# A change to a kernel

A Trainium2 kernel in Tile. Each change is traced through the code before it is run; then its result is given, and at the end why.

## The inputs

From the reference program:

~~~python
D_MODEL = 1024
BATCH = 1
SEQ = 256
DEPTH = 2
GRID_W = 64
CTX_LEN = 256
HEAD_DIM = 64
N_BRANCH = 4
BRANCH_W = 256
MLA_HEADS = 4
MLA_NOPE = 64
MLA_ROPE = 32
MLA_V = 64
MLA_Q_RANK = 256
MLA_KV_RANK = 256
ML_HEADS = 4
ML_HEAD_DIM = 64
ML_CHUNK = 128
WG_HEADS = 4
WG_KV_HEADS = 2
WINDOW = 128
Q_BLOCK = 128
FN_GROUPS = 4
FN_GROUP_W = 64
D_FF = 2816
ROPE_BASE = 10000.0
EPS = 1e-6
IN_SPLITS = (MLA_Q_RANK, MLA_KV_RANK, MLA_ROPE,
             ML_HEADS * ML_HEAD_DIM, ML_HEADS * ML_HEAD_DIM, ML_HEADS * ML_HEAD_DIM, ML_HEADS * ML_HEAD_DIM, 4 * ML_HEADS,
             WG_HEADS * HEAD_DIM, WG_KV_HEADS * HEAD_DIM, WG_KV_HEADS * HEAD_DIM,
             FN_GROUPS * FN_GROUP_W)
D_IN = sum(IN_SPLITS)
kernel_name = "hybrid_dit_mla_mlstm_swa_fnet"
_drawn_inputs = setup_inputs
def setup_inputs(seed: int = 0) -> dict:
    key = jax.random.key(seed)
    ks = jax.random.split(key, 32)
    f32 = jnp.float32
    L, D = DEPTH, D_MODEL
    def nrm(k, shape, scale=1.0):
        return jax.random.normal(k, shape, f32) * scale
    def gain(k, shape):
        return 1.0 + nrm(k, shape, 0.05)
    f_bias = jnp.linspace(3.0, 6.0, ML_HEADS, dtype=f32)
    b_ml_gates = jnp.concatenate([
        nrm(ks[14], (L, ML_HEADS), 0.1),
        f_bias + nrm(ks[15], (L, ML_HEADS), 0.1),
        nrm(ks[16], (L, ML_HEADS), 0.1),
        f_bias + nrm(ks[17], (L, ML_HEADS), 0.1)], axis=-1)
    return {
        "x": nrm(ks[0], (BATCH, SEQ, D)),
        "c": nrm(ks[1], (BATCH, D)),
        "ctx": nrm(ks[2], (BATCH, CTX_LEN, D)),
        "c_ctx": nrm(ks[3], (D,)),
        "w_mod": nrm(ks[4], (L, D, 6 * D), 0.5 * D ** -0.5),
        "b_mod": nrm(ks[5], (L, 6 * D), 0.02),
        "g_pre_mix": gain(ks[6], (L, D)),
        "g_post_mix": gain(ks[7], (L, D)),
        "g_pre_ffn": gain(ks[8], (L, D)),
        "g_post_ffn": gain(ks[9], (L, D)),
        "w_in": nrm(ks[10], (L, D, D_IN), D ** -0.5),
        "g_qa": gain(ks[11], (L, MLA_Q_RANK)),
        "w_uq": nrm(ks[12], (L, MLA_Q_RANK, MLA_HEADS * (MLA_NOPE + MLA_ROPE)), MLA_Q_RANK ** -0.5),
        "g_kva": gain(ks[13], (L, MLA_KV_RANK)),
        "w_ukv": nrm(ks[18], (L, MLA_KV_RANK, MLA_HEADS * (MLA_NOPE + MLA_V)), MLA_KV_RANK ** -0.5),
        "w_ml_conv": nrm(ks[19], (L, 3, 2 * ML_HEADS * ML_HEAD_DIM), 3 ** -0.5),
        "b_ml_gates": b_ml_gates,
        "wg_sink": nrm(ks[20], (L, WG_HEADS), 0.5),
        "w_gate": nrm(ks[21], (L, N_BRANCH, D, D), D ** -0.5),
        "b_gate": nrm(ks[22], (L, N_BRANCH, D), 0.02),
        "w_branch": nrm(ks[23], (L, N_BRANCH, BRANCH_W, D), BRANCH_W ** -0.5),
        "w_out": nrm(ks[24], (L, D, D), D ** -0.5),
        "w_up": nrm(ks[25], (L, D, 2 * D_FF), D ** -0.5),
        "w_ffn_conv": nrm(ks[26], (L, 3, D_FF), 3 ** -0.5),
        "b_ffn_conv": nrm(ks[27], (L, D_FF), 0.02),
        "w_down": nrm(ks[28], (L, D_FF, D), D_FF ** -0.5),
    }
def setup_inputs(seed=0):
    import zlib
    import numpy as np
    out = dict(_drawn_inputs(seed))
    spreads = {}
    factors = {'g_post_ffn': 2.732,
     'g_qa': 8.0,
     'g_kva': 8.0,
     'wg_sink': 8.0,
     'b_gate': 8.0,
     'b_ffn_conv': 7.67}
    for name, (base, spread) in spreads.items():
        noise = np.random.default_rng([zlib.crc32(name.encode()), seed]).standard_normal(out[name].shape)
        drawn = base * np.exp(spread * noise) if base else spread * noise
        out[name] = jnp.asarray(drawn.astype(out[name].dtype))
    for name, factor in factors.items():
        out[name] = (out[name] * factor).astype(out[name].dtype)
    return out
~~~

## The kernel

This version passes the check below. Parts that the changes do not touch are left out, as marked.

~~~python
from contextlib import ExitStack, nullcontext
from itertools import chain
import numpy as np
import concourse.bass as bass
import concourse.tile as tile
from concourse import mybir
from concourse._compat import with_exitstack
F32 = mybir.dt.float32
F32R = mybir.dt.float32r
BF16 = mybir.dt.bfloat16
I32 = mybir.dt.int32
AF = mybir.ActivationFunctionType
ALU = mybir.AluOpType
AX = mybir.AxisListType
D = 1024
KT = D // 128
SEQ = 256
CTX = 256
T = CTX + SEQ
NT = T // 128
L = 2
D_FF = 2816
NF = D_FF // 128
GRID_W = 64
EPS = 1e-6
BIG = 1e30
MLA_SCALE = 96.0 ** -0.5
WG_SCALE = 0.125
V_BMOD, V_GPRE, V_GPOST, V_GPREF, V_GPOSTF = 0, 48, 56, 64, 72
V_GQA, V_GKVA, V_MLCONV, V_BGATE = 80, 82, 84, 96
V_FCONV, V_FB, V_MLB, V_SINK, V_N = 128, 194, 216, 232, 236
C_ID, C_ONE, C_DFT, C_CC, C_CS = 0, 128, 256, 768, 896
C_WCOS, C_WSIN, C_MCOS, C_MSIN = 1024, 1280, 1536, 1792
C_TU, C_TL, C_K = 2048, 2176, 2304
C_MASK, C_N = 2304, 2816
WMAX = 1024
FG = (8, 7, 7)
NA, NB = 432, 256
KA, KB = 2, 4
AHEAD = 2
LOOK = 2
HOLD = (1, 3)
def constants():
# ... lines 44 to 49 left out
    dft = np.concatenate([np.cos(ang)[:, 0:129], np.sin(ang)[:, 1:128]], 1) / 16
    c[:, C_DFT:C_DFT + 512] = dft.reshape(2, 128, 256).transpose(1, 0, 2).reshape(128, 512)
    m = np.arange(64)
    ang = 2 * np.pi * ((m[:, None] * m[None, :]) % 64) / 64
# ... lines 54 to 58 left out
    def tables(nf):
        inv = (np.float32(10000.0) ** (-np.arange(nf, dtype=np.float32) / np.float32(nf))).astype(np.float32)
        cos, sin = [], []
        for pos in (row, col):
            a = (inv[:, None] * pos[None, :]).astype(np.float32)
            cos += [np.cos(a.astype(np.float64))] * 2
            sin += [-np.sin(a.astype(np.float64)), np.sin(a.astype(np.float64))]
        return np.concatenate(cos), np.concatenate(sin)
# ... lines 67 to 80 left out
def fm(a):
    return np.swapaxes(a.reshape(a.shape[:-1] + (-1, 128)), -1, -2)
def tiles_fm(w):
    l, k, m = w.shape
    return w.reshape(l, k // 128, 128, m // 128, 128).transpose(0, 3, 2, 1, 4).reshape(l, m // 128, 128, -1)
def pack(x, c, ctx, c_ctx, w_mod, b_mod, g_pre_mix, g_post_mix, g_pre_ffn, g_post_ffn,
         w_in, g_qa, w_uq, g_kva, w_ukv, w_ml_conv, b_ml_gates, wg_sink,
         w_gate, b_gate, w_branch, w_out, w_up, w_ffn_conv, b_ffn_conv, w_down):
    A = {}
    A["x"] = np.concatenate([ctx[0], x[0]], 0).T.reshape(KT, 128, T).transpose(1, 0, 2)
    A["c"] = np.stack([fm(c[0]), fm(c_ctx)], -1).reshape(128, 16)
    A["consts"] = constants()
    w = w_mod.reshape(L, KT, 128, 48, 4, 32)
    w = np.concatenate([w[:, :, :, a:b] for a, b in [(i + j, i + j + 2) for i in (0, 2, 4, 6) for j in (0, 8)] + [(16, 48)]], 3).reshape(L, KT, 128, 6, 8, 4, 32)
    A["wmod"] = w.transpose(0, 3, 1, 2, 5, 4, 6).reshape(L, 6, KT, 128, 1024)
    gates = np.concatenate([b_ml_gates[:, 0:4], b_ml_gates[:, 8:12], b_ml_gates[:, 4:8], b_ml_gates[:, 12:16]], 1)
    A["vecs"] = np.concatenate([
        fm(b_mod), fm(g_pre_mix), fm(g_post_mix), fm(g_pre_ffn), fm(g_post_ffn), fm(g_qa), fm(g_kva),
        fm(w_ml_conv).transpose(0, 2, 1, 3).reshape(L, 128, 12),
        fm(b_gate).transpose(0, 2, 1, 3).reshape(L, 128, 32),
        fm(w_ffn_conv).transpose(0, 2, 1, 3).reshape(L, 128, 3 * NF), fm(b_ffn_conv),
        np.broadcast_to(gates[:, None], (L, 128, 16)), np.broadcast_to(wg_sink[:, None], (L, 128, 4))], 2)
    assert A["vecs"].shape[2] == V_N
    o = np.cumsum([0, 256, 256, 32, 256, 256, 256, 256, 16, 256, 128, 128, 256])
    seg = [w_in[:, :, o[i]:o[i + 1]] for i in range(12)]
    wq = seg[8]
    fmc = np.concatenate([seg[0], seg[1], seg[3], seg[4], seg[6],
                          wq[:, :, 0:64], wq[:, :, 128:192], wq[:, :, 64:128], wq[:, :, 192:256], seg[9]], 2)
    A["win"] = tiles_fm(fmc)
    g = seg[7]
    g = np.concatenate([g[:, :, 0:4], g[:, :, 8:12], g[:, :, 4:8], g[:, :, 12:16]], 2)
    for n, t in (("wta", np.concatenate([seg[5], seg[10], g, seg[2]], 2)), ("wtb", seg[11])):
        A[n] = t.reshape(L, KT, 128, -1).transpose(0, 2, 1, 3).reshape(L, 128, -1)
    q = w_uq.reshape(L, 2, 128, 4, 96)
    zz = np.zeros((L, 2, 128, 32), w_uq.dtype)
    heads = []
    for h in range(4):
        nope, rope = q[:, :, :, h, :64], q[:, :, :, h, 64:]
        heads.append(np.concatenate([nope, rope, zz] if h % 2 == 0 else [rope, zz, nope], 3))
    A["wuq"] = np.stack(heads, 1).transpose(0, 3, 1, 2, 4).reshape(L, 128, 1024)
    kv = w_ukv.reshape(L, 2, 128, 4, 128)
    A["wukv"] = np.concatenate([kv[..., :64].reshape(L, 2, 128, 256), kv[..., 64:].reshape(L, 2, 128, 256)], 3) \
        .transpose(0, 2, 1, 3).reshape(L, 128, 1024)
    A["wgate"] = tiles_fm(w_gate.transpose(0, 2, 1, 3).reshape(L, D, 4 * D))
    A["wbr"] = w_branch.reshape(L, 4, 2, 128, 2, 512).transpose(0, 1, 4, 3, 2, 5).reshape(L, 4, 2, 128, 1024)
    A["wout"] = tiles_fm(w_out)
    up = tiles_fm(w_up).reshape(L, 2, NF, 128, 1024)
    A["wup"] = up.transpose(0, 2, 1, 3, 4)
    A["wdn"] = tiles_fm(w_down)
    return {k: np.ascontiguousarray(v) for k, v in A.items()}
class Net:
    def __init__(self, ctx, tc, A, dbg=None):
        self.tc, self.nc, self.A, self.dbg = tc, tc.nc, A, dbg
        pool = lambda n, **k: ctx.enter_context(tc.tile_pool(name=n, **k))
        self.cp = pool("cp", bufs=1)
        self.wp = pool("wp", bufs=3)
        self.up = pool("up", bufs=16)
        self.hp = pool("hp", bufs=16)
        self.tp = pool("tp", bufs=6)
        self.sp = pool("sp", bufs=3)
        self.dp = pool("dp", bufs=2, space=bass.MemoryType.DRAM)
        self.ps = pool("ps", bufs=4, space=bass.MemoryType.PSUM)
        self.n = 0
    def nm(self, s):
        self.n += 1
        return f"{s}_{self.n}"
    def u(self, shape, dt=F32):
        return self.up.tile([128] + list(shape), dt, tag="u", name=self.nm("u"))
    def t2(self, shape, dt=F32, tag="t2", bufs=None):
        tag = {"kwg": "kr", "P": "pp", "PT": "pp", "ytm": "pp", "dg": "pp", "yt": "pp", "cv": "pp"}.get(tag, tag)
        bufs = {"t2": 8, "rs": 2, "kr": 2, "pp": 5, "tg": 2}[tag]
        return self.tp.tile([128] + list(shape), dt, tag=tag, name=self.nm(tag), bufs=bufs)
    def sm(self, shape, tag, dt=F32, bufs=3):
        return self.sp.tile([128] + list(shape), dt, tag=tag, name=self.nm(tag), bufs=bufs)
    def pg(self, shape):
        return self.ps.tile([128] + list(shape), F32, tag="g", name=self.nm("pg"), bufs=3)
    def pa(self, shape):
        return self.ps.tile([128] + list(shape), F32, tag="a", name=self.nm("pa"), bufs=5)
    def pf(self, shape):
        self.turn = not getattr(self, "turn", False)
        return self.pa(shape) if self.turn else self.pg(shape)
    def weights(self, src, cols, ahead=False, pool=False, dve=False):
        return self.parts(self.staged(src, cols), cols, ahead, pool, dve)
    def staged(self, src, cols):
        st = self.wp.tile([128, WMAX], F32, tag="st", name=self.nm("st"))
        self.nc.sync.dma_start(out=st[:, :cols], in_=src)
        return st
    def parts(self, st, cols, ahead=False, pool=False, dve=False):
        nc = self.nc
        if ahead:
            hi, lo = self.u([WMAX], F32R), self.u([WMAX], F32R)
        else:
            hi = self.wp.tile([128, WMAX], F32R, tag="wh", name=self.nm("wh"))
            lo = self.wp.tile([128, WMAX], F32R, tag="wl", name=self.nm("wl"))
        held = self.held > 0
        self.held -= 1
        with self.tc.issue_after(self.act) if held else nullcontext():
            nc.scalar.copy(hi[:, :cols], st[:, :cols])
        with self.tc.issue_after(self.res) if held else nullcontext():
            (nc.gpsimd if (ahead or held or pool) and not dve else nc.vector).tensor_tensor(lo[:, :cols], st[:, :cols], hi.bitcast(F32)[:, :cols], op=ALU.subtract)
        return hi, lo
    def stream(self, srcs):
        first = [self.staged(*s) for s in srcs[:LOOK + 1]]
        yield
        got = [self.parts(t, n) for t, (_, n) in zip(first, srcs)]
        yield
        for i in range(len(srcs)):
            while len(got) < min(i + 1 + LOOK, len(srcs)):
                got.append(self.weights(*srcs[len(got)]))
            yield got[i]
    def mm3_steps(self, out, pairs, n=None):
        mm = self.nc.tensor.matmul
        n = n or len(pairs)
        for i, (ah, al, bh, bl) in enumerate(pairs):
            mm(out, ah, bh, start=i == 0, stop=False)
            mm(out, ah, bl, start=False, stop=False)
            mm(out, al, bh, start=False, stop=i == n - 1)
            yield 3 * bh.shape[-1]
    def mm3(self, out, pairs):
        for _ in self.mm3_steps(out, pairs):
            pass
    def gemm_steps(self, out, w, x, cols, k0=0, m=128, ms=128, off=0):
        wh, wl = w
        pairs = []
        for k, (xh, xl) in enumerate(x):
            s = slice(off + (k0 + k) * ms, off + (k0 + k) * ms + m)
            pairs.append((wh[:, s], wl[:, s], xh[:, cols], xl[:, cols]))
        return self.mm3_steps(out, pairs)
    def gemm(self, *args, **kw):
        for _ in self.gemm_steps(*args, **kw):
            pass
    def fill(self, us):
        self.owed = min(self.owed, 0) + us * 2400
        while self.owed > 0 and self.fillers:
            try:
                self.owed -= next(self.fillers[0])
            except StopIteration:
                self.fillers.pop(0)
    def finish(self, f):
        while f in self.fillers:
            self.fill(1)
        self.owed = 0
    def gemm_tm(self, outs, x, ws, n, kg):
        steps = []
        for tt, out in outs:
            cols = slice(tt * 128, tt * 128 + 128)
            pairs = []
            for k, (xh, xl) in enumerate(x):
                s = slice((k % kg) * n, (k % kg) * n + n)
                pairs.append((k // kg, s, xh[:, cols], xl[:, cols]))
            steps.append(self.mm3_steps(out, ((xh, xl, ws[i][0][:, s], ws[i][1][:, s]) for i, s, xh, xl in pairs), len(pairs)))
        return zip(*steps, strict=True)
    def split(self, hi, lo, src, scale=None):
        nc = self.nc
        if scale is None:
            nc.scalar.copy(hi, src)
            nc.vector.tensor_tensor(lo, src, hi.bitcast(F32), op=ALU.subtract)
        else:
            nc.scalar.activation(hi, src, AF.Copy, scale=scale)
            nc.vector.scalar_tensor_tensor(lo, src, scale, hi.bitcast(F32), op0=ALU.mult, op1=ALU.subtract)
    def stack_q(self, dst, src, cols):
        nc = self.nc
        for i in range(2):
            own, oth = slice(64 * i, 64 * i + 64), slice(64 - 64 * i, 128 - 64 * i)
            nc.scalar.copy(dst[own, i, cols], src[own, cols])
            nc.vector.tensor_tensor(dst[oth, i, cols], src[own, cols], dst.bitcast(F32)[own, i, cols], op=ALU.subtract)
    def stack_k(self, hi, lo, src, cols):
        nc = self.nc
        for i in range(2):
            own, oth = slice(64 * i, 64 * i + 64), slice(64 - 64 * i, 128 - 64 * i)
            nc.scalar.copy(hi[own, i, cols], src[own, cols])
            nc.scalar.copy(hi[oth, i, cols], src[own, cols])
            nc.vector.tensor_tensor(lo[own, cols], src[own, cols], hi.bitcast(F32)[own, i, cols], op=ALU.subtract)
    def rsqrt(self, v):
        nc = self.nc
        stt, tt, ts = nc.vector.scalar_tensor_tensor, nc.vector.tensor_tensor, nc.vector.tensor_scalar
        y, s, nh, a, e, t, z, b, r = (self.sm([16], f"n{i}", bufs=3 if i == 8 else 1)[:v.shape[0], :v.shape[-1]] for i in range(9))
        ts(y.bitcast(I32), v.bitcast(I32), -0.5, float(0x5f3759df), op0=ALU.mult, op1=ALU.add)
        tt(a, y, y, op=ALU.mult)
        ts(s, y, 0.375, None, op0=ALU.mult)
        tt(e, a, v, op=ALU.mult)
# ... lines 262 to 264 left out
        tt(a, z, z, op=ALU.mult)
        tt(b, a, nh, op=ALU.mult)
        stt(r, b, 1.5, z, op0=ALU.add, op1=ALU.mult)
        return r
    def spread(self, r):
        n = r.shape[-1]
        ps = self.pa([T])
        for j in range(n):
            self.nc.tensor.transpose(ps[:, j * 128:j * 128 + 128], r[:, j:j + 1].to_broadcast([128, 128]), self.ident)
        return ps[:, :n * 128]
    def sums(self, out, parts, n):
        prev = None
        for j in range(n):
            for i, p in enumerate(parts):
                ins = self.nc.tensor.matmul(out[:, j:j + 1], p[:, j * 128:j * 128 + 128], self.one[:, 0:1], start=i == 0, stop=i == len(parts) - 1)
                if i == 0:
                    self.chain(ins, prev)
            prev = (ins.ins if hasattr(ins, "ins") else ins).name
    def squares(self, tiles, cols):
        nc = self.nc
        w = cols.stop - cols.start
        part = []
        for i in range(0, len(tiles), 2):
            a, b = self.t2([w]), self.t2([w])
            nc.scalar.activation(a, tiles[i][:, cols], AF.Square)
            nc.scalar.activation(b, tiles[i + 1][:, cols], AF.Square)
            nc.vector.tensor_tensor(a, a, b, op=ALU.add)
            part.append(a)
        return part
    def rstd(self, tiles, cols, room):
        n = (cols.stop - cols.start) // 128
        part = self.squares(tiles, cols)
        room(0)
        ps = self.pa([NT])
        self.sums(ps, part, n)
        room(1)
        v = self.sm([16], "nv", bufs=1)[:, :n]
        self.nc.vector.tensor_scalar(v, ps[:, :n], 1.0 / (128 * len(tiles)), EPS, op0=ALU.mult, op1=ALU.add)
        return self.spread(self.rsqrt(v))
    def new_pair(self):
        return tuple(self.hp.tile([128, T], F32R, tag="h", name=self.nm(n)) for n in ("hh", "hl"))
    def new_h(self):
        return [self.new_pair() for _ in range(KT)]
    def modulate(self, h, m, segs, r, Am, Bm, vector=False):
        for _ in self.modulate_steps(h, m, segs, r, Am, Bm, vector):
            pass
# ... lines 311 to 325 left out
    def post_tile(self, src, m, segs, G, more):
# ... lines 327 to 329 left out
        new = [self.t2([T]) for _ in range(3 if more else 1)]
# ... lines 331 to 342 left out
        else:
            self.last3 = [t[:, oc] for t in new]
            if oc.stop == T:
                self.act = getattr(act, "ins", act)
                self.held = 3
    def post_sums(self, parts, first):
        for i, p in parts:
            o = self.s12[32 * i - 32:32 * i] if i else self.s0
            self.nc.tensor.matmul(o[:, :p.shape[-1]], self.one[:, :o.shape[0]], p, start=first, stop=not first)
    def post_runs(self, segs):
        self.s0, self.s12 = self.pa([T]), self.pa([T])
        self.post_sums(enumerate([t[:, self.span(segs)] for t in self.run3]), True)
    def fold(self, ps, w):
        p = ps.shape[0]
        tr = self.t2([w])[:p]
        self.nc.vector.transpose(tr, ps[:, :w])
        return tr.rearrange("p (j r) -> p j r", r=32)[:, :, 0]
    def unfold(self, r, o):
        J = r.shape[-1]
        self.nc.vector.transpose(o.rearrange("p (j r) -> p j r", r=32), r.unsqueeze(2).to_broadcast([128, J, 32]))
    def post_end(self, segs, more):
# ... lines 364 to 367 left out
        J = w // 32
# ... lines 369 to 371 left out
        parts = list(enumerate(self.last3))
# ... lines 373 to 398 left out
    def closing(self, ws, product, segs, G, more):
        self.rb, self.rx = (self.t2([T], tag="rs") for _ in range(2))
        for i, seg in enumerate(segs):
# ... lines 402 to 404 left out
            for m, w in ws:
                ps = self.pg([T])
                for k, _ in enumerate(product(ps, m, w, cs)):
                    if i:
# ... lines 409 to 413 left out
                        count += 1
                    if len(segs) == 1 and m == KT - 1 and k == 5:
                        self.post_runs([seg])
                self.post_tile(ps if product.direct else self.acc[:, m], m, [seg], G, more)
                if i and m == KT - 2:
                    for j in range(KT):
                        self.scale(j, early)
        if len(segs) > 1:
            for j in range(4):
                self.residual(j, early)
    def scale(self, m, segs):
        acc = self.acc[:, m, self.span(segs)]
        ins = self.nc.gpsimd.tensor_tensor(acc, acc, self.rb[:, self.span(segs)], op=ALU.mult)
        if m == KT - 1:
            self.res = getattr(ins, "ins", ins)
    def residual(self, m, segs, dve=False):
        x = self.xcols(m, self.span(segs))
        (self.nc.gpsimd if m == 0 and not dve else self.nc.vector).tensor_tensor(x, x, self.acc[:, m, self.span(segs)], op=ALU.add)
    def in_order(self):
        return self.tc.manual_schedule(engines={mybir.EngineType.DVE})
    def span(self, segs):
        return slice(segs[0][0].start, segs[-1][0].stop)
    def xcols(self, m, oc):
        return self.x[m][:, oc.start - self.xc0:oc.stop - self.xc0]
    def streams(self, c0):
        return [(slice(s, s + 256), 1 if s == 0 else 0) for s in (0, 256) if s >= c0]
    def load_x(self, c0, queue=None):
        nc = self.nc
        self.x, self.xt, self.xc0 = [], [], c0
        n = 2 * T // (T - c0)
        for m in range(0, KT, n):
            t = self.u([n, T - c0])
            (queue or nc.gpsimd).dma_start(out=t, in_=self.xd[:, m:m + n, c0:])
            self.xt.append(t)
            self.x += [t[:, i] for i in range(n)]
    def spill(self, m, c0, c1, queue=None):
        n = 2 * T // (T - c0)
        if m % n == n - 1:
            (queue or self.nc.gpsimd).dma_start(out=self.xd[:, m - n + 1:m + 1, c1:], in_=self.xt[m // n][:, :, c1 - c0:])
    def start(self):
        nc, A = self.nc, self.A
        self.k = self.cp.tile([128, C_K], F32, tag="k", name="k")
        self.vec = [self.cp.tile([128, V_N], F32, tag=f"vec{l}", name=f"vec{l}") for l in range(L)]
        cin = self.cp.tile([128, 16], F32, tag="cin", name="cin")
        self.xms = self.cp.tile([128, T // 32], F32, tag="xms", name="xms")
        self.cs = self.cp.tile([128, KT, 32], F32, tag="cs", name="cs")
# ... lines 460 to 466 left out
        self.col = self.cp.tile([128, 2, 32], F32, tag="col", name="col")
# ... lines 468 to 472 left out
    def start2(self):
        nc, A = self.nc, self.A
# ... lines 475 to 479 left out
        self.sel = self.cp.tile([128, 8], F32R, tag="sel", name="sel")
        nc.gpsimd.memset(self.sel.bitcast(F32), 0.0)
        for i in range(3):
            nc.vector.tensor_copy(self.sel[32 * i:32 * i + 8], self.ident[0:8, 0:8])
        self.idb = self.cp.tile([128, 128], BF16, tag="idb", name="idb")
        self.masks = self.cp.tile([128, 4, 128], BF16, tag="masks", name="masks")
        nc.vector.tensor_copy(self.idb, self.ident)
        nc.vector.tensor_copy(self.masks, wm.rearrange("p (a b) -> p a b", a=4))
    def kc(self, o, n, p=slice(0, 128)):
        return self.k[p, o:o + n]
    def mod_rounds(self, l, rounds, queue, vector=(), parts=1):
        nc = self.nc
        if rounds[0] == 0:
            self.mods[l] = self.cp.tile([128, 48, 2], F32, tag=f"mod{l}", name=f"mod{l}")
        mods = self.mods[l]
        todo = [(r, q, k) for r in rounds for q in range(parts) for k in range(KT)]
        loaded = []
        n = 256 // parts
        def load():
            if todo:
                r, q, k = todo.pop(0)
                st = self.u([4, n])
                queue.dma_start(out=st, in_=self.A["wmod"][l, r, k].rearrange("p (g n) -> p g n", g=4)[:, :, n * q:n * q + n])
                loaded.append((r, q, k, st))
        def steps():
            b = self.vec[l][:, V_BMOD:V_BMOD + 48].unsqueeze(2).to_broadcast([128, 48, 2])
            while loaded or todo:
                if not loaded:
                    load()
                r, q, k, st = loaded.pop(0)
                if r in vector:
                    if k == 0:
                        sums = [self.u([4, 256]) for _ in range(2 if l < L - 1 or r < 2 else 1)]
                    for i, t in enumerate(sums):
                        if k == 0:
                            nc.vector.tensor_scalar(t, st, self.cs[:, k, i:i + 1], None, op0=ALU.mult)
                        else:
                            nc.vector.scalar_tensor_tensor(t, st, self.cs[:, k, i:i + 1], t, op0=ALU.mult, op1=ALU.add)
                    if k == KT - 1:
                        yield 1
                        ps = self.pa([256])
                        for i, t in enumerate(sums):
                            for g in range(4):
                                nc.tensor.matmul(ps[32 * g:32 * g + 32], self.col[:, i], t[:, g], start=i == 0, stop=i == len(sums) - 1)
                else:
                    if k == 0:
                        ps = self.pa([n])
                    for g in range(4):
                        nc.tensor.matmul(ps[32 * g:32 * g + 32], self.cs[:, k], st[:, g], start=k == 0, stop=k == KT - 1)
                if k == KT - 1:
                    tr = self.t2([n], tag="kr")
                    nc.vector.transpose(tr, ps)
                    src = tr.rearrange("p (t c) -> p t c", c=32)[:, :, 0:2]
                    if r < 2:
                        a = 2 // parts
                        src = src.rearrange("p (a s m) t -> p a s m t", a=a, s=2)
                        for i in range(2):
                            o = slice(8 * i + 4 * r + 2 * q, 8 * i + 4 * r + 2 * q + 2 * a)
                            fold = lambda t: t.rearrange("p (a m) t -> p a m t", a=a)
                            nc.vector.tensor_tensor(fold(mods[:, o]), src[:, :, i], fold(b[:, o]), op=ALU.add)
                    else:
                        o = slice(8 * r, 8 * r + 8)
                        nc.vector.tensor_tensor(mods[:, o], src, b[:, o], op=ALU.add)
                load()
                yield 1200
        return steps(), load
    def gain(self, l, seg, vcol, plus_one, name, ms=(0, KT), o=None):
        nc = self.nc
        if o is None:
            o = self.cp.tile([128, KT, 2], F32, tag=f"{name}{l}", name=f"{name}{l}")
        n = ms[1] - ms[0]
        g = self.vec[l][:, vcol + ms[0]:vcol + ms[1]].unsqueeze(2).to_broadcast([128, n, 2])
        src = self.mods[l][:, seg * 8 + ms[0]:seg * 8 + ms[1]]
        dst = o[:, ms[0]:ms[1]]
        if plus_one:
            nc.vector.scalar_tensor_tensor(dst, src, 1.0, g, op0=ALU.add, op1=ALU.mult)
        else:
            nc.vector.tensor_tensor(dst, src, g, op=ALU.mult)
        return o
    def shift(self, l, seg):
        return self.mods[l][:, seg * 8:seg * 8 + 8]
    def rope(self, dst, src, cos, sin, perm):
        nc = self.nc
        n = dst.shape[0]
        b = dst.base_partition() if hasattr(dst, "base_partition") else None
        w = dst.shape[-1]
        full = self.t2([w])
        t = full[self.rows]
        nc.vector.stream_shuffle(t, src, perm)
        nc.vector.tensor_tensor(t, t, sin, op=ALU.mult)
        nc.vector.tensor_tensor(dst, src, cos, op=ALU.mult)
        nc.vector.tensor_tensor(dst, dst, t, op=ALU.add)
    def win(self, l, t, h, cols):
        w = self.weights(self.A["win"][l, t], 1024)
        ps = self.pg([T])
        self.gemm(ps[:, cols], w, h, cols)
        return ps
    def win_steps(self, l, t, h, cols):
        w = self.weights(self.A["win"][l, t], 1024)
        ps = self.pg([T])
        yield from self.gemm_steps(ps[:, cols], w, h, cols)
        return ps
    def tm_weights(self, l, i, ahead=False, pool=False):
        name, n, kg, i = ("wta", NA, KA, i) if i < 4 else ("wtb", NB, KB, i - 4)
        return self.weights(self.A[name][l][:, kg * i * n:kg * (i + 1) * n], kg * n, ahead, pool)
    def tm_start(self, h, abreast):
        self.tm = [self.pf([T]) for _ in range(NT)]
        tiles = [(tt, ps[:, :NA]) for tt, ps in enumerate(self.tm)]
        self.tm_steps = chain.from_iterable(self.gemm_tm(tiles[i:i + abreast], h, self.wtm, NA, KA) for i in range(0, NT, abreast))
    def token_major(self, l, h, c0):
        nc = self.nc
        self.vml = self.u([NT, 4, 65])
        self.vwg = self.cp.tile([128, NT, 2, 64], F32, tag="vwg", name=self.nm("vwg"))
        self.gt = self.cp.tile([128, NT, 16], F32, tag="gt", name=self.nm("gt"))
# ... lines 594 to 597 left out
        for _ in self.tm_steps:
            pass
        for tt, ps in enumerate(self.tm):
# ... lines 601 to 605 left out
        for tt in range(c0 // 128, NT):
# ... lines 607 to 610 left out
    def newy(self):
        return self.u([2, T], F32R), self.u([2, T], F32R)
    def fnet(self, l, c0):
# ... lines 614 to 617 left out
        for si, (cs, _) in enumerate(self.streams(c0)):
# ... lines 619 to 627 left out
        for f in range(2):
# ... lines 629 to 637 left out
            self.split(yh[:, f, c], yl[:, f, c], y[:, 0:n].rearrange("p s t -> p (s t)"))
            self.fill(1.3)
        yield yh, yl
    def chain(self, ins, prev):
        if prev is not None:
            self.tc.add_manual_dep(ins.ins if hasattr(ins, "ins") else ins, prev, mybir.DependencyInfo(
                mybir.DependencyClass.NoSync, mybir.DependencyReason.DATA), reason="one accumulation at a time in a bank")
    def pv(self, O, j, lhs, rhs, prev):
        n = len(lhs)
        for i in range(n):
            ins = self.nc.tensor.matmul(O[:, j], lhs[i], rhs[i], start=i == 0, stop=i == n - 1)
            if i == 0:
                self.chain(ins, prev)
        return (ins.ins if hasattr(ins, "ins") else ins).name
    def to_fm(self, ytm, tt, y, mul=None):
        nc = self.nc
        yh, yl = y
        cs = slice(tt * 128, tt * 128 + 128)
        ps = self.pa([2, 128])
        for f in range(2):
            nc.tensor.transpose(ps[:, f], ytm[:, f * 128:f * 128 + 128], self.ident)
        if mul is not None:
            t = self.t2([2, 128])
            nc.vector.tensor_tensor(t, ps, mul[:, :, cs], op=ALU.mult)
            ps = t
        self.split(yh[:, :, cs], yl[:, :, cs], ps)
    def attend(self, tts, score, v_of, scale, y, room, lead, sinks=None, masks=None):
        nc = self.nc
        def scores(tt, h):
            n = T if tt >= 2 else CTX
            S = self.pa([T])
            m = masks is not None and tt >= 2
            ops = score(h, slice(tt * 128, tt * 128 + 128), slice(0, n))
            for i, (q, k) in enumerate(ops):
                nc.tensor.matmul(S[:, :n], q, k, start=i == 0, stop=i == len(ops) - 1 and not m)
            if m:
                other = 3 if tt == 2 else 2
                nc.tensor.matmul(S[:, other * 128:other * 128 + 128], self.idb, self.masks[:, tt], start=False, stop=True)
            nm, nb, den, rec = (self.sm([1], t) for t in ("nm", "nbias", "den", "rec"))
            nc.vector.tensor_reduce(nm, S[:, :n], axis=AX.X, op=ALU.max, negate=True)
            if sinks is None:
                nc.vector.tensor_scalar(nb, nm, scale, None, op0=ALU.mult)
            else:
                nc.vector.tensor_scalar(nb, nm, scale, sinks[0][:, h:h + 1], op0=ALU.mult, op1=ALU.min)
            P = self.t2([T], tag="P")
            nc.scalar.activation(P[:, :n], S[:, :n], AF.Exp, bias=nb, scale=scale, accum_out=den)
            if sinks is not None:
                es = self.sm([1], "es")
                nc.scalar.activation(es, nb, AF.Exp, bias=sinks[1][:, h:h + 1])
                nc.vector.tensor_tensor(den, den, es, op=ALU.add)
            nc.vector.reciprocal(rec, den)
            nc.vector.tensor_scalar(P[:, :n], P[:, :n], rec, None, op0=ALU.mult)
            return S, P
        def turn(tt, h, S, P):
            n = T if tt >= 2 else CTX
            for j in range(n // 128):
                nc.tensor.transpose(S[:, j * 128:j * 128 + 128], P[:, j * 128:j * 128 + 128], self.ident)
            PT = self.t2([T], tag="PT")
            if h % 2:
                nc.scalar.copy(PT[:, :n], S[:, :n])
            else:
                nc.vector.tensor_copy(PT[:, :n], S[:, :n])
            return PT
        def values(tt, f, PT, state):
            n = T if tt >= 2 else CTX
            if f == 0:
                state[:] = [self.pa([2, 128]), None]
            O, prev = state
            for j in range(n // 128):
                for i in range(2):
                    ins = nc.tensor.matmul(O[64 * i:64 * i + 64, f], v_of(j, 2 * f + i), PT[i][:, j * 128:j * 128 + 128],
                                           start=j == 0, stop=j == n // 128 - 1)
                    if j == 0:
                        self.chain(ins, prev)
            state[1] = (ins.ins if hasattr(ins, "ins") else ins).name
            if f == 1:
                cs = slice(tt * 128, tt * 128 + 128)
                self.split(y[0][:, :, cs], y[1][:, :, cs], O)
        items = [(tt, h) for tt in tts for h in range(4)]
        a, b, pair, state = None, None, [], [None, None]
        for it in items + [None] * 2:
            new = scores(*it) + it if it else None
            self.fill(room[0] + (lead if it is items[0] else 0))
            if b:
                pair.append(b[0])
                if len(pair) == 2:
                    values(b[1][0], b[1][1] // 2, pair, state)
                    pair = []
            b = (turn(*a[2:], *a[:2]), a[2:]) if a else None
            self.fill(room[1])
            a = new
    def normed(self, l, src, cols, g, r):
        hi, lo = self.newy()
        for i in range(2):
            self.nc.vector.scalar_tensor_tensor(src[:, i, cols], src[:, i, cols], self.vec[l][:, g + i:g + i + 1], r, op0=ALU.mult, op1=ALU.mult)
            self.split(hi[:, i, cols], lo[:, i, cols], src[:, i, cols])
        return [(hi[:, i], lo[:, i]) for i in range(2)]
    def pause(self, i, c0):
        self.fill(1.5 + i)
        self.between(((4, 0), (0, 5))[c0 > 0][i])
    def mla(self, l, h, c0):
        nc = self.nc
        allc = slice(0, T)
        oc = slice(c0, T)
        vec = self.vec[l]
# ... lines 743 to 746 left out
        qk = self.mlstm_qk(l, h, c0)
        self.fillers.append(qk)
        def queries(i):
            ps = self.win(l, i, h, oc)
            nc.scalar.copy(cq[:, i, oc], ps[:, oc])
# ... lines 752 to 758 left out
        for tt in range(NT):
# ... lines 760 to 765 left out
        K = [self.u([2, T]) for _ in range(2)]
        V = self.u([NT, 4, 64])
# ... lines 768 to 772 left out
        for tt in range(NT):
# ... lines 774 to 782 left out
        yf = next(fourier)
        self.fillers.append(self.merge(l, 3, h, yf, c0, True))
        Q = [self.u([2, T]) for _ in range(2)]
        for hd in range(4):
# ... lines 787 to 792 left out
            self.rope(q[rows, CTX:], ps[rows, CTX:], self.kc(C_MCOS, 256, rows), self.kc(C_MSIN, 256, rows), perm)
        self.fill(1)
        self.between((2, 3)[c0 > 0])
        rs = [slice(0, 96), slice(0, 128)]
        y = self.newy()
        room = (1.2, 1.2)
        self.attend(range(c0 // 128, NT), lambda i, q, k: [(Q[i // 2][rs[i % 2], i % 2, q], K[i // 2][rs[i % 2], i % 2, k])],
                    lambda j, i: V[:, j, i], MLA_SCALE, y, room, 2)
        self.finish(qk)
        return yf, y
    def window_qk(self, l, h, c0):
# ... lines 804 to 808 left out
        def roped(ps, c0):
            t = self.t2([T])
            if c0 == 0:
                nc.scalar.copy(t[:, :CTX], ps[:, :CTX])
            self.rope(t[:, CTX:], ps[:, CTX:], cos, sin, perm)
            return t
        KH, KL = self.u([2, T], F32R), self.t2([T], F32R, tag="kwg")
        ps = yield from self.win_steps(l, 12, h, allc)
        self.stack_k(KH, KL, roped(ps, 0), allc)
        Q = [self.u([2, T], F32R) for _ in range(2)]
# ... lines 819 to 822 left out
    def window(self, l, h, c0):
        nc = self.nc
        Q, KH, KL = self.wqk
# ... lines 826 to 830 left out
        room = (1.5, 1.1) if c0 == 0 else (1.2, 1.0)
# ... lines 832 to 836 left out
    def conv3(self, dst, ps, segs, w, bias=None):
        nc = self.nc
        kw = {} if bias is None else {"bias": bias}
        cs = slice(segs[0].start, segs[-1].stop)
        n = len(segs)
        nc.scalar.activation(dst[:, cs], ps[:, cs], AF.Identity, scale=w[1], **kw)
        d = dst[:, cs].rearrange("p (s t) -> p s t", s=n)
        p = ps[:, cs].rearrange("p (s t) -> p s t", s=n)
        nc.vector.scalar_tensor_tensor(d[:, :, 1:], p[:, :, :255], w[0], d[:, :, 1:], op0=ALU.mult, op1=ALU.add)
        nc.vector.scalar_tensor_tensor(d[:, :, :255], p[:, :, 1:], w[2], d[:, :, :255], op0=ALU.mult, op1=ALU.add)
    def mlstm_gates(self, l):
        nc = self.nc
        sm = lambda tag: self.cp.tile([128, NT, 8], F32, tag=tag, name=self.nm(tag))
# ... lines 850 to 883 left out
        for tt in range(NT):
# ... lines 885 to 888 left out
        MM = self.u([2, T])
        M = [MM[0:8, d] for d in range(2)]
# ... lines 891 to 902 left out
        P = self.u([2, T], F32R)
# ... lines 904 to 911 left out
        E = sm("gE")
        nc.scalar.activation(E, m, AF.Exp, scale=-1.0)
        return b, P, E
    def mlstm_qk(self, l, h, c0):
# ... lines 916 to 918 left out
        Q, KH, KL = [], [], None
        segs_q = [cs for cs, _ in self.streams(c0)]
        segs_k = [cs for cs, _ in self.streams(0)]
        for i in range(4):
# ... lines 923 to 930 left out
            if i == 2:
                KL = self.u([2, T], F32R)
# ... lines 933 to 940 left out
    def mlstm_og(self, l, h, c0):
        nc = self.nc
        oc = slice(c0, T)
        og = self.og = self.u([2, T])
        for i in range(2):
            ps = yield from self.win_steps(l, 8 + i, h, oc)
            nc.scalar.activation(og[:, i, oc], ps[:, oc], AF.Tanh, scale=0.5)
            nc.vector.tensor_scalar(og[:, i, oc], og[:, i, oc], 0.5, 0.5, op0=ALU.mult, op1=ALU.add)
    def mlstm(self, l, h, c0):
# ... lines 950 to 956 left out
        def wcols(W, d, j, a, c):
            if not ctx_out:
                return W[d][:, j, a * 128 - c0:c * 128 - c0]
            o = 256 * (j // 2)
            return W[d][j // 2][:, j % 2, a * 128 - o:c * 128 - o]
        def decays(hd):
            if ctx_out:
                W = [[self.u([2, T])] for _ in range(2)]
# ... lines 965 to 967 left out
            else:
                W = [self.u([NT, T - c0]) for _ in range(2)]
# ... lines 970 to 989 left out
            return W
        def scores(hd, W):
            rows = slice(64 * (hd % 2), 64 * (hd % 2) + 64)
            for j in range(NT):
                ps = self.pa([T])
                qs = max(q0, 2 if j >= 2 else 0)
                ks, q = slice(j * 128, j * 128 + 128), Q[hd // 2][:, hd % 2, qs * 128:]
                nc.tensor.matmul(ps[:, qs * 128:], KH[hd // 2][:, hd % 2, ks], q, start=True, stop=False)
                nc.tensor.matmul(ps[:, qs * 128:], KL[rows, hd // 2, ks], q[rows], start=False, stop=True)
                for d in range(2):
                    runs = [list(r) for r in full[d][j]] + [[j, j + 1]]
                    runs = sorted([max(a, q0), c] for a, c in runs if max(a, q0) < c)
                    merged = []
                    for a, c in runs:
                        if merged and merged[-1][1] == a:
                            merged[-1][1] = c
                        else:
                            merged.append([a, c])
                    for a, c in merged:
                        cs = slice(a * 128, c * 128)
                        w = wcols(W, d, j, a, c)
                        nc.vector.scalar_tensor_tensor(w, ps[:, cs], 0.125, w, op0=ALU.mult, op1=ALU.mult)
                self.fill(room[1])
        def values(hd, W):
            parts = []
            for d in range(2):
                O = self.pa([NT, 65])
                prev = None
                for tt in range(q0, NT):
                    js = [j for j in range(NT) if j == tt or any(a <= tt < c for a, c in full[d][j])]
                    prev = self.pv(O, tt, [wcols(W, d, j, tt, tt + 1) for j in js],
                                   [self.vml[:, j, hd] for j in js], prev)
                rec = self.sm([NT], "mrec")
                parts.append((O, rec))
            return parts
        def norms(hd, parts):
            ts = slice(q0, NT)
            for d, (O, rec) in enumerate(parts):
# ... lines 1028 to 1039 left out
        Q, KH, KL = self.mlqk
        room = (4.0, 0.8, 2.0) if ctx_out else (2.0, 0.4, 1.5)
        self.fill(3)
        W = decays(0)
        for hd in range(4):
# ... lines 1045 to 1050 left out
            if hd < 3:
                W = decays(hd + 1) if ctx_out else W2
# ... lines 1053 to 1056 left out
        for tt in range(q0, NT):
# ... lines 1058 to 1088 left out
    def mixer(self, l, h, c0):
        nc = self.nc
        oc = slice(c0, T)
        self.acc = self.cp.tile([128, KT, T], F32, tag="acc", name=self.nm("acc"))
# ... lines 1093 to 1112 left out
    def halve(self, al, m, c0):
        n = slice(0, T - c0)
        self.split(al[m][0][:, n], al[m][1][:, n], self.acc[:, m, c0:], scale=0.5)
    def project(self, l, al, c0, G, load):
        segs = self.streams(c0)
        oc = slice(c0, T)
        room = 4 if c0 == 0 else 6
        ws = []
        def product(ps, m, w, cs):
            return self.gemm_steps(ps[:, cs], w, al, slice(cs.start - c0, cs.stop - c0))
# ... lines 1123 to 1138 left out
    def first_weights(self, l, i):
        if i == 0:
            self.ahead = [[] for _ in range(AHEAD)]
        self.ahead[i // 2].append(self.weights(self.A["wup"][l, i // 2, i % 2], 1024, True, dve=l > 0))
# ... lines 1143 to 1167 left out
    def ffn_weights(self, l):
        j0 = 0
        srcs = []
        for n in FG:
            srcs += [(self.A["wup"][l, j, i], 1024) for j in range(max(j0, AHEAD), j0 + n) for i in range(2)]
            srcs += [(self.A["wdn"][l, m][:, 128 * j0:128 * (j0 + n)], 128 * n) for m in range(KT)]
            j0 += n
        self.ws = self.stream(srcs)
        next(self.ws)
    def ffn(self, l, h, c0, more):
# ... lines 1178 to 1180 left out
        self.acc = self.cp.tile([128, KT, T], F32, tag="acc", name=self.nm("acc"))
        j0 = 0
        for n in FG:
            g = []
            for j in range(j0, j0 + n):
                g.append(self.u([2, T], F32R))
                self.ffn_up(l, h, j, g[-1], segs)
                self.fill(0.5)
            if j0 + n == NF:
                if self.fillers:
                    self.finish(self.fillers[-1])
                G = self.gain(l, 5, V_GPOSTF, False, "G2")
# ... lines 1193 to 1195 left out
            def product(ps, m, w, cs):
                yield from self.gemm_steps(ps[:, cs], w, x, cs)
                y = self.acc[:, m, cs]
                if j0 == 0:
                    nc.scalar.copy(y, ps[:, cs])
                else:
                    nc.vector.tensor_tensor(y, y, ps[:, cs], op=ALU.add)
# ... lines 1203 to 1205 left out
            for m in range(KT):
                w = next(self.ws)
                if not final or m < KT - HOLD[len(segs) - 1]:
                    open_ms.append(m)
                    steps.append(product(self.pf([T]), m, w, oc))
                    if c0 > 0 and m == 0:
                        continue
                    for _ in zip(*steps, strict=True):
                        pass
                    if m in (2, 5):
                        self.fill(0.5)
                    for i in open_ms:
                        if final:
                            self.post_tile(self.acc[:, i], i, self.streams(c0), G, more)
                    steps, open_ms = [], []
                else:
                    ws.append((m, w))
            if final and more:
                self.wtm = [self.tm_weights(l + 1, i, True) for i in range(2)]
# ... lines 1225 to 1227 left out
    def between(self, n=1):
        for _ in range(n):
            while self.queue:
                try:
                    next(self.queue[0])
                    break
                except StopIteration:
                    self.queue.pop(0)
    def run(self):
        nc = self.nc
        self.start()
        self.queue, self.fillers, self.owed, self.held, self.mods = [], [], 0, 0, {}
        part = self.squares(self.x, slice(0, T))
        ps = self.pa([T])
        for i, p in enumerate(part):
            nc.tensor.matmul(ps, self.one, p, start=i == 0, stop=i == len(part) - 1)
        nc.vector.tensor_scalar(self.xms, self.fold(ps, T), 1.0 / D, EPS, op0=ALU.mult, op1=ALU.add)
        rb = self.t2([T], tag="rs")
        self.unfold(self.rsqrt(self.xms), rb)
        h = self.new_h()
        A = None
        self.wtm = []
        mod, load = self.mod_rounds(0, (0, 1), nc.sync, parts=2)
        for _ in range(KT):
            load()
        after = ((), (7,), (3, 7), (3, 7, 7))
        for q in range(4):
            self.wtm += [self.tm_weights(0, i, i >= 3) for i in ((0,), (1,), (2,), (3, 4))[q]]
            for k in range(KT):
                next(mod)
                for _ in range(after[q].count(k)):
                    next(self.tm_steps)
            ms = (2 * q, 2 * q + 2)
            A, B = self.gain(0, 1, V_GPRE, True, "A1", ms, A), self.shift(0, 0)
            for m in range(*ms):
                self.modulate(h, m, self.streams(0), rb, A, B, True)
            if q == 0:
                self.tm_start(h, NT)
        self.start2()
        mod, load = self.mod_rounds(0, (2, 3, 4), nc.gpsimd, (3,))
        self.queue = [mod]
        for l in range(L):
            last = l == L - 1
# ... lines 1271 to 1274 left out
            if last:
                mod, load = self.mod_rounds(1, (4,), nc.gpsimd)
                self.queue = [mod]
            later, self.load = self.mod_rounds(1, (5,) if last else (0, 1, 3), nc.sync, () if last else (1, 3))
            al = self.mixer(l, h, c0)
            while self.queue:
                self.between()
            self.fillers = [later]
            if not last:
                self.fillers.append(self.mod_rounds(0, (5,), nc.sync, (5,))[0])
            with self.tc.manual_schedule(engines={mybir.EngineType.SP}):
                h = self.channel(l, al, c0, self.load)
    def channel(self, l, al, c0, load):
        nc = self.nc
        last = l == L - 1
        segs = self.streams(c0)
        G = self.gain(l, 2, V_GPOST, False, "G1")
        self.load_x(c0)
        self.project(l, al, c0, G, load)
        self.ffn_weights(l)
        h = self.new_h()
        self.xd = self.dp.tile([128, KT, T], F32, tag="xd", name=self.nm("xd"))
        A, B = self.gain(l, 4, V_GPREF, True, "A2"), self.shift(l, 3)
        for seg in segs:
            open_steps = []
            with self.in_order() if last else nullcontext():
                if last:
                    self.post_end([seg], True)
                    self.fill(1.5)
                if seg is segs[-1]:
                    for m in range(KT):
                        self.scale(m, [seg])
                for m in range(KT):
                    if seg is not segs[-1] and m == 4:
                        self.post_end(segs[1:], True)
                    if seg is segs[-1] or m >= 4:
                        self.residual(m, [seg], last)
                    open_steps.append(self.modulate_steps(h, m, [seg], self.rx, A, B))
                    next(open_steps[-1])
                    while len(open_steps) > (1 if last and m < KT - 1 else 0):
                        next(open_steps.pop(0), None)
                    if seg is segs[0] and m == (KT - 1 if c0 == 0 else 0):
                        next(self.ws)
                    if seg is segs[-1]:
                        self.spill(m, c0, c0)
        self.ffn(l, h, c0, not last)
# ... lines 1321 to 1333 left out
        mod, load = self.mod_rounds(1, (2,), nc.sync)
# ... lines 1335 to 1337 left out
        A, B = self.gain(l + 1, 1, V_GPRE, True, "A1"), self.shift(l + 1, 0)
        self.xd = self.dp.tile([128, KT, T], F32, tag="xd", name=self.nm("xd"))
# ... lines 1340 to 1355 left out
        for _ in range(2 * KT):
# ... lines 1357 to 1360 left out
def tile_net(ctx: ExitStack, tc: tile.TileContext, A, dbg=None):
    with tc.manual_schedule(engines={mybir.EngineType.PE}):
        Net(ctx, tc, A, dbg).run()
def kernel(**inputs):
    import concourse.bacc as bacc
    from concourse.bass_utils import run_bass_kernel_spmd
    arrays = pack(**{k: np.asarray(v) for k, v in inputs.items()})
    nc = bacc.Bacc("TRN2", target_bir_lowering=False, num_devices=1)
    A = {k: nc.dram_tensor(k, v.shape, mybir.dt.from_np(v.dtype), kind="ExternalInput").ap() for k, v in arrays.items()}
    A["out"] = nc.dram_tensor("out", (KT, 128, SEQ), F32, kind="ExternalOutput").ap()
    with tile.TileContext(nc) as tc:
        tile_net(tc, A)
    r = run_bass_kernel_spmd(nc, [arrays], core_ids=[0])
    out = r.results[0]["out"]
    return np.ascontiguousarray(out.reshape(D, SEQ).T[None])
~~~

## The check

Each version is built for the chip and then run in the instruction-level simulator with its race detector on. The run must end, and the outputs must be finite and agree with the reference within bounds. A version can fail by a data race, a semaphore race, a deadlock, NaN or inf, wrong values, a read of memory that it has not written, or a refusal by the build. The simulator fills memory that was never written with NaN and refuses most reads of bytes that still belong to an earlier tile. Tile gives a tile its slot at its first write; tiles of one tag take their slots in the order in which the code first writes them, while other ready work may be reordered; a deadlock over slots is found when the kernel is built.

## Change 1, to the kernel above

~~~diff
--- before.py
+++ after.py
@@ -713,18 +713,16 @@
             if f == 1:
                 cs = slice(tt * 128, tt * 128 + 128)
                 self.split(y[0][:, :, cs], y[1][:, :, cs], O)
-        items = [(tt, h) for tt in tts for h in range(4)]
-        a, b, pair, state = None, None, [], [None, None]
+        state = [None, None]
+        items = [(tt, f) for tt in tts for f in range(2)]
+        a, b = None, None
         for it in items + [None] * 2:
-            new = scores(*it) + it if it else None
-            self.fill(room[0] + (lead if it is items[0] else 0))
+            new = ([scores(it[0], 2 * it[1] + i) for i in range(2)], it) if it else None
+            self.fill(2 * room[0] + (lead if it is items[0] else 0))
             if b:
-                pair.append(b[0])
-                if len(pair) == 2:
-                    values(b[1][0], b[1][1] // 2, pair, state)
-                    pair = []
-            b = (turn(*a[2:], *a[:2]), a[2:]) if a else None
-            self.fill(room[1])
+                values(*b[1], b[0], state)
+            b = ([turn(a[1][0], 2 * a[1][1] + i, *a[0][i]) for i in range(2)], a[1]) if a else None
+            self.fill(2 * room[1])
             a = new
     def normed(self, l, src, cols, g, r):
         hi, lo = self.newy()
~~~

### Trace

1. Diff, in order.
   - `state = [None, None]` moves up and keeps its shape.
   - `items` goes from (tt, h) over four heads to (tt, f) over two pairs.
   - `pair` disappears.
   - `new` now holds two (S, P) results, so tag "a" (PSUM, 5 slots) and tag "pp" (SBUF, 5 slots) see two allocations in a row. The small tags nm, nbias, den, rec and es (3 slots each) do too.
   - `self.fill` takes `2 * room[0]` and `2 * room[1]`.
   - `values` gets `*b[1], b[0], state`.
   - `turn` is called twice per trip. No shape or flag inside `scores`, `turn` or `values` changes.

2. Do the arguments land right? `new` is `([ (S,P), (S,P) ], (tt, f))`. `turn(a[1][0], 2 * a[1][1] + i, *a[0][i])` gives (tt, h, S, P) with h = 0,1 for f = 0 and 2,3 for f = 1. `values(*b[1], b[0], state)` gives (tt, f, [PT0, PT1], state), and it reads `v_of(j, 2 * f + i), PT[i]`. Head 2f+i meets its own PT, as it did with `pair` and `b[1][1] // 2`. The indices agree.

3. First and last trips, with four tts (8 items). Trip 0 makes scores(0), and a and b are None, so only fills follow. Trip 1 makes scores(1) and turns item 0. Trip 2 makes scores(2), takes values(0), and turns item 1. Trip 8 has `it` None: values(6), turn of 7. Trip 9: values(7), and a is None so b becomes None. Every item is consumed, and f = 1 of each tt reaches `self.split(y[0][:, :, cs], ...)`. With two tts (4 items) the trips end at 5 in the same way. `it is items[0]` with `it` None is False, so that expression is sound.

4. Is O kept correctly across trips? `state[:] = [self.pa([2, 128]), None]` runs at f = 0 and f = 1 follows one trip later. No other `values` call falls between them. `self.chain(ins, prev)` still orders the accumulations: j starts at 0 with `start=j == 0` for halves i = 0 and 1, which lie on partitions 0-63 and 64-127. These are different quadrants, whose groups are independent by the Trainium skill's PSUM page. For f = 1, `prev` is f = 0's last matmul. A start clears bits and not data, so f = 0's finished columns stay.

5. PSUM tag "a", 5 slots, PE in program order (`manual_schedule(engines={mybir.EngineType.PE})`). Trip 1 holds S0 pair and S1 pair: 4. `turn` then copies S0 out and releases it. Trip 2 holds S1 pair, S2 pair and O(tt 0): 5. Trip 3 has S1 released by its PT copies, so S2 pair, S3 pair and O make 5; values(1) closes O and the split releases it. Trip 4 holds S3 pair and S4 pair, and then the next O: 5 again, after the first O's split. The split waits on values(1), which is earlier PE work. So attention by itself fits exactly and waits only on earlier PE work. The old loop peaked at 3 and left 2.

6. Could a filler need a tag "a" slot at that moment? In trip 3 the first `fill` comes while all five are held, and O and S2 are released only by PE work behind the filler. A filler writing a `pa` tile there would wait on later PE instructions in a fixed order, which is a cycle. Which fillers run?
   - In `mla`, `qk` is appended first. The sibling helper `win_steps` uses `self.pg([T])`, tag "g" with its own 3 slots; part of `mlstm_qk` is left out.
   - `merge(l, 3, ...)` is appended next, and it is left out entirely.
   - `mlstm_og` also uses `win_steps`.
   - `mod_rounds`, which does take `self.pa`, is driven in this phase from `self.queue` by `between`, and no `between` stands inside `attend`.

   The printed fillers stay on "g". `merge` cannot be decided, and this is the open risk.

7. Tag "pp", 5 slots: P, PT and the `cv`, `yt` aliases share it. At trip k the live tiles are P(k-1) pair and PT(k-2) pair: 4. P(k)0 takes the fifth and P(k)1 is a sixth. Is that a cycle? P(k)1 is first written by `nc.scalar.activation(P[:, :n], ...)` on ScalarE, which must wait for values(k-2) to finish reading a PT. On PE, values(k-2) follows scores(k)'s matmuls into S(k)0 and S(k)1 and the filler matmuls. None of those matmuls reads P(k)1, so values(k-2) goes ahead and frees two slots.

8. Continuing step 7: the two freed slots go to P(k)1 and PT(k-1)0. PT(k-1)1 then needs one. P(k-1)0 is released after `nc.tensor.transpose(S..., P...)` of the first `turn`, which does not depend on any PT. So PT(k-1)1 takes it. Next, P(k+1)0 takes P(k-1)1's slot, freed by the second turn's transposes. S(k-1) is released by the PT copies, in time for S(k+1). The chain closes on earlier PE work every time.

9. If a filler's conv output were in "pp", written after P(k)1 in tag order, it would also wait for values(k-2). Can filler PE work in the same fill depend on it? A fill is 2 × 1.2 × 2400 = 5760 units. A full-width `win_steps` yields 8 × 3 × 512 = 12288, and one on 256 columns yields 6144. So at most one "g" tile ends in such a fill and one more starts, against 3 slots. With `lead` the first fill is 10560, but at trip 0 "pp" holds only two tiles of attention. No cycle appears in the printed lines.

10. Small tiles: nm is read by nb, nb by the Exp, den by the reciprocal and rec by the scaling of P. Two `scores` calls in a row use two of 3 slots. The fourth call may wait on the first's last reader; for rec that is `tensor_scalar(P..., rec)` on VectorE, which depends on P(k) slots already shown to be freed. It closes.

11. Does the altered fill total matter? The old loop had 18 trips at 2.4 µs plus 2; the new has 10 at 4.8 plus 2, a little more. Fillers pop in list order, `fill` stops when the list is empty, and `self.finish(qk)` still follows. Filler inputs such as `yf` are made before `attend`.

12. New operand legality: no instruction form, dtype or engine changes. GpSimd is not given PSUM. Two adjacent S tiles sit in different banks, and Tile orders engines per bank.

13. Weighing: indices, accumulation order and "pp" close. The riskiest new access is the fifth tag "a" tile, closed by `bufs=5` in `pa` and by the split that releases O before the next one. A deadlock remains possible only if the hidden `merge` takes tag "a" inside a fill. The printed lines give no such write, so the forecast is that the version passes, with deadlock as the alternative.

Verdict before the run: it passes the check (chance of passing: 60 in 100).

### Result

The version deadlocked.

~~~text
DeadlockException: Deadlock detected!
Tile wh_343_1603 (needed by I-1605, InstTensorCopy from kernel.py::178) is waiting for a slot of tag 'wh' of pool 'wp' (bufs=3); all of that tag's slots are held by wh_284_1401, wh_287_1407, wh_321_1515.
Tile pa_302_1454 (needed by I-1455, InstMatmult from kernel.py::708) is waiting for a slot of tag 'a' of pool 'ps' (bufs=5); all of that tag's slots are held by pa_168_927, pa_266_1338, pa_272_1350, pa_290_1418, pa_296_1430.
Tile st_405_1823 (needed by I-1824, InstDMACopy from kernel.py::166) is waiting for a slot of tag 'st' of pool 'wp' (bufs=3); all of that tag's slots are held by st_342_1601, st_368_1703, st_402_1817.
Tile pp_301_1438 (needed by I-1439, InstActivation from kernel.py::683) is waiting for a slot of tag 'pp' of pool 'tp' (bufs=5); all of that tag's slots are held by pp_271_1346, pp_277_1358, pp_278_1373, pp_279_1377, pp_295_1426.
If the tiles on a line above must be live at the same time, raise bufs= for their tag or give some of them another tag.
  line 1369, in kernel: with tile.TileContext(nc) as tc:
~~~

## Trying a fix

Numbers come in steps of six per `scores`: tag "a" is held by pa_266, pa_272 (item 1), pa_290, pa_296 (item 2) and older pa_168. pa_302, the O of line 708, finds no slot, so values(0) cannot free pp_278 and pp_279, and pp_301 waits too. pa_168 is likely the `ps = self.pa([n])` of `mod_rounds`, opened at k == 0 and left accumulating across `attend`. The `new` line set this off: it allocates both S tiles before either old one is turned, giving 2 + 2 + 1 attention tiles beside an outside one. A repair must cut attention to the old peak of three. Turning each old head just before scoring its successor does so in both callers; shifting `between` counts would rest on left-out lines.

~~~diff
--- before.py
+++ after.py
@@ -718,11 +718,16 @@
         a, b = None, None
         for it in items + [None] * 2:
-            new = ([scores(it[0], 2 * it[1] + i) for i in range(2)], it) if it else None
-            self.fill(2 * room[0] + (lead if it is items[0] else 0))
             if b:
                 values(*b[1], b[0], state)
-            b = ([turn(a[1][0], 2 * a[1][1] + i, *a[0][i]) for i in range(2)], a[1]) if a else None
-            self.fill(2 * room[1])
-            a = new
+            turned, scored = [], []
+            for i in range(2):
+                if a:
+                    turned.append(turn(a[1][0], 2 * a[1][1] + i, *a[0][i]))
+                self.fill(room[1])
+                if it:
+                    scored.append(scores(it[0], 2 * it[1] + i))
+                self.fill(room[0] + (lead if it is items[0] and i == 0 else 0))
+            b = (turned, a[1]) if a else None
+            a = (scored, it) if it else None
     def normed(self, l, src, cols, g, r):
         hi, lo = self.newy()
~~~

At most two S tiles and one O are live, so pa_168 fits and one "a" slot stays free. `values` frees the old PT pair before new ones are written, leaving "pp" at four or fewer live at each fill. Every slot wait then points at earlier PE work. The new risk is filler timing: the fills come in other places and total slightly more than in the old loop, which could disturb hidden fillers' "g", "u" or weight tiles. That risk is modest. Chance of passing: 84 in 100.

The patched version passed the check.

The run confirms that taking `values` first and alternating `turn` and `scores`, tried together, cure the fault for the check; the patched version was not run on a chip. That `pa_168` belongs to `mod_rounds` stays a reading that leans on left-out lines. "must cut attention to the old peak of three" is too strong: four beside one outside tile also fit `bufs=5`. The forecast's "one O" omits an earlier O awaiting its split. Items and `values` stay paired; back-to-back scoring of a pair is given up.

## Why change 1 failed

The rule: a tag's tile waits until one of its `bufs` slots is released, and the build stops on a cycle of such waits. It comes from Tile's slot allocation together with the PE order fixed by `manual_schedule`. Before the change, attention held two S tiles and one O at its peak, so tag "a" had two slots left for a tile opened earlier.

On a chip. The build stops while the instructions are being ordered, so no program exists and nothing reaches a chip.

The trace in hindsight. Step 5 counted "S1 pair, S2 pair and O(tt 0): 5" and let attention fill all five slots, assuming that nothing made earlier still held one. Step 6 met the likely allocator and dismissed it: "`mod_rounds`, which does take `self.pa`, is driven in this phase from `self.queue` by `between`, and no `between` stands inside `attend`". But a tile opened before `attend` stays held. If each `pause` index is used once and no left-out line steps the queue, the printed counts in `pause` and `between((2, 3)[c0 > 0])` give 4 + 0 + 2 = 6 steps for c0 = 0, short of KT = 8. For c0 > 0 they give 0 + 5 + 3 = 8.

Step 7's "values(k-2) goes ahead" fails because it looked only at "pp" and not at the slot for O. Step 8 rests on it, and so do step 10's "P(k) slots already shown to be freed" and step 13's claim that "pp" closes. Step 13's "closed by `bufs=5`" falls with step 5. Its "only if the hidden `merge` takes tag "a" inside a fill" is false, since a tile held from before `attend` was enough. Whether `merge` takes tag "a" inside a fill stays undecided: it is not printed, and the pass of the patched version shows only that no cycle is left there.

To carry over. When a change makes more tiles of one tag live at once under a fixed PE order, add to the peak the tiles of that tag opened earlier and not yet released. In a round outside `vector`, a `mod_rounds` generator paused between `k == 0` and `k == KT - 1` keeps its PSUM tile.
